# A change to a kernel

A Trainium2 kernel in Tile for eight cores. Each change is traced through the code before it is run; then its result is given, and at the end why.

## The inputs

From the reference program:

~~~python
D_MODEL = 1024
BATCH = 1
SEQ = 1024
DEPTH = 1
HEAD_DIM = 64
N_Q_HEADS = 8
N_KV_HEADS = 2
ATTN_WIDTH = N_Q_HEADS * HEAD_DIM
KV_WIDTH = N_KV_HEADS * HEAD_DIM
CONV_WIDTH = D_MODEL - ATTN_WIDTH
MIX_WIDTH = ATTN_WIDTH + CONV_WIDTH
CONV_KERNEL = 31
WINDOW = 128
BLOCK = 128
ROPE_THETA = 10000.0
EPS = 1e-6
IN_WIDTH = ATTN_WIDTH + 2 * KV_WIDTH + ATTN_WIDTH + 2 * CONV_WIDTH + CONV_WIDTH
kernel_name = "hybrid_swa_sink_conformer_adaln"
_drawn_inputs = setup_float32
def setup_float32(seed: int = 0) -> dict:
    key = jax.random.key(0)
    ks = jax.random.split(key, 16)
    f32 = jnp.float32
    n = lambda k, shape, s: jax.random.normal(k, shape, f32) * s
    return {
        "x": n(ks[0], (BATCH, SEQ, D_MODEL), 1.0),
        "c": n(ks[1], (BATCH, D_MODEL), 1.0),
        "w_ada": n(ks[2], (DEPTH, D_MODEL, 3 * D_MODEL), 0.5 * D_MODEL ** -0.5),
        "b_ada": n(ks[3], (DEPTH, 3 * D_MODEL), 0.02),
        "norm_w": 1.0 + n(ks[4], (DEPTH, D_MODEL), 0.02),
        "w_in": n(ks[5], (DEPTH, D_MODEL, IN_WIDTH), D_MODEL ** -0.5),
        "q_norm_w": 1.0 + n(ks[6], (DEPTH, HEAD_DIM), 0.02),
        "k_norm_w": 1.0 + n(ks[7], (DEPTH, HEAD_DIM), 0.02),
        "sinks": n(ks[8], (DEPTH, N_Q_HEADS), 0.5),
        "conv_w": n(ks[9], (DEPTH, CONV_KERNEL, CONV_WIDTH), CONV_KERNEL ** -0.5),
        "conv_b": n(ks[10], (DEPTH, CONV_WIDTH), 0.02),
        "ln_w": 1.0 + n(ks[11], (DEPTH, CONV_WIDTH), 0.02),
        "ln_b": n(ks[12], (DEPTH, CONV_WIDTH), 0.02),
        "w_out": n(ks[13], (DEPTH, MIX_WIDTH, D_MODEL), MIX_WIDTH ** -0.5),
    }
def setup_float32(seed=0):
    import zlib
    import numpy as np
    out = dict(_drawn_inputs(seed))
    spreads = {}
    factors = {'b_ada': 7.04,
     'norm_w': 8.0,
     'q_norm_w': 8.0,
     'k_norm_w': 8.0,
     'sinks': 64.0,
     'conv_b': 26.486,
     'ln_w': 39.335,
     'ln_b': 40.595}
    for name, (base, spread) in spreads.items():
        noise = np.random.default_rng([zlib.crc32(name.encode()), seed]).standard_normal(out[name].shape)
        drawn = base * np.exp(spread * noise) if base else spread * noise
        out[name] = __import__('jax').numpy.asarray(drawn.astype(out[name].dtype))
    for name, factor in factors.items():
        out[name] = (out[name] * factor).astype(out[name].dtype)
    return out
def setup_inputs():
    return {k: jnp.asarray(v).astype(jnp.bfloat16) for k, v in setup_float32(0).items()}
~~~

## The kernel

This version passes the check below.

~~~python
import contextlib
import numpy as np
import ml_dtypes
from concourse import bass, mybir
from concourse.libnrt import PhysicalAddress, get_dma_mask_from_physical, logical_to_physical_core_id
F32 = mybir.dt.float32
F32R = mybir.dt.float32r
BF16 = mybir.dt.bfloat16
I32 = mybir.dt.int32
ACT = mybir.ActivationFunctionType
ALU = mybir.AluOpType
AX = mybir.AxisListType
S, D, DH = 1024, 1024, 64
KT = D // 128
CK = 31
EPS = 1e-6
NEG = -1.0e30
GROUPS = [list(range(8))]
BF = ml_dtypes.bfloat16
def input_shard_spec():
    return {
        "w_ada": (None, ("core_a", "core_b", "hbm"), None),
        "c": (None, ("core_a", "core_b", "hbm")),
    }
def _tables():
    inv = 10000.0 ** (-np.arange(0, DH, 2, dtype=np.float32) / DH)
    ang = np.arange(S, dtype=np.float32)[:, None] * inv[None, :]
    cs = np.zeros((S, 128), np.float32)
    cs[:, 0:32] = cs[:, 32:64] = np.cos(ang)
    cs[:, 64:96] = -np.sin(ang)
    cs[:, 96:128] = np.sin(ang)
    qi = np.arange(128)[:, None]
    kj = np.arange(256)[None, :]
    dist = qi + 128 - kj
    ok = (dist >= 0) & (dist < 128)
    m = np.where(ok, 0.0, NEG).astype(np.float32)
    m0 = np.where(ok & (kj >= 128), 0.0, NEG).astype(np.float32)
    tab = np.zeros((8, 128, 256), np.float32)
    flg = np.zeros((8, 128, 4), np.float32)
    masks = np.zeros((8, 128, 2, 256), np.float32)
    for c in range(8):
        rg, g = c // 2, c % 2
        for b in range(2):
            tab[c, :, b * 128 : b * 128 + 128] = cs[rg * 256 + b * 128 : rg * 256 + b * 128 + 128]
        flg[c, :, 0] = 0.0 if rg == 0 else 1.0
        flg[c, :, 1] = 1.0 - g
        flg[c, :, 2] = g
        masks[c, :, 0] = m0 if rg == 0 else m
        masks[c, :, 1] = m
    return tab.reshape(8 * 128, 256), flg.reshape(8 * 128, 4), masks.reshape(8 * 128, 512).astype(BF)
class _InOrder:
    def __init__(self, tc, eng):
        self.tc, self.eng, self.prev = tc, eng, None
    def add(self, i):
        if self.prev is not None:
            self.tc.add_manual_dep(
                i.ins, self.prev.ins.name,
                mybir.DependencyInfo(mybir.DependencyClass.NoSync, mybir.DependencyReason.DATA), reason="issue order",
            )
        self.prev = i
        return i
    def __getattr__(self, name):
        call = getattr(self.eng, name)
        return lambda *a, **k: self.add(call(*a, **k))
def _route(arm, rank):
    me = arm.logical % 8
    base = arm.logical - me
    node = arm.node_id_4
    src = logical_to_physical_core_id(arm.logical, node)
    dst = logical_to_physical_core_id(base + rank, node)
    pa = PhysicalAddress.from_phys(dst, node_id=node)
    mask = get_dma_mask_from_physical(src, dst)
    return dict(pid=pa.pnc, routing_id=pa.rid, dma_engine_mask=mask), bin(mask).count("1")
def kernel(tc, ins, outs):
    nc = tc.nc
    V, SC, G, PE, SY = engines = [_InOrder(tc, e) for e in (nc.vector, nc.scalar, nc.gpsimd, nc.tensor, nc.sync)]
    tab_np, flg_np, mask_np = _tables()
    tab_d = nc.inline_tensor(tab_np, name="percore")
    flg_d = nc.inline_tensor(flg_np, name="flagtab")
    mask_d = nc.inline_tensor(mask_np, name="masktab")
    id_d = nc.inline_tensor(np.eye(128).astype(BF), name="identtab")
    pid = nc.partition_id()
    g = pid % 2
    oth = (pid + 1) % 2
    rg2 = (pid // 2) * 2
    x = ins["x"][0]
    w_in = ins["w_in"][0]
    w_out = ins["w_out"][0]
    w_ada = ins["w_ada"][0]
    out = outs[0][0]
    wcols = w_out.rearrange("k (c f) -> k c f", c=2)
    xcols = x.rearrange("k (c f) -> k c f", c=2)
    def after(dma, other):
        tc.add_manual_dep(
            dma.ins, other.ins.name,
            mybir.DependencyInfo(mybir.DependencyClass.Sync, mybir.DependencyReason.DATA), reason="hold bulk load",
        )
    with contextlib.ExitStack() as st:
        sb = st.enter_context(tc.sbuf_pool(name="sb", bufs=1))
        ps = st.enter_context(tc.psum_pool(name="ps", bufs=1))
        def T(shape, dt, name):
            return sb.tile(shape, dt, name=name)
        def B(bank, shape, name, dt=F32):
            return ps.tile(shape, dt, tag=f"b{bank}", name=name)
        cvec = T([128, 1], BF16, "cvec")
        ident = T([128, 128], BF16, "ident")
        wada = T([128, 2 * D], BF16, "wada")
        wadg = T([128, D], BF16, "wadg")
        xx = T([128, 3, D], BF16, "xx")
        vec = T([4 * KT, 128], BF16, "vec")
        lvec = T([6, 128], BF16, "lvec")
        cwn = T([CK, 256], BF16, "cwn")
        tab = T([128, 256], F32, "tab")
        flg = T([128, 4], F32, "flg")
        mask = T([128, 2, 256], BF16, "mask")
        wqk = T([128, 5, DH], BF16, "wqk")
        snk = T([128, 4], BF16, "snk")
        wqkv = T([128, KT, 384], BF16, "wqkv")
        wu = [T([128, KT, 256], BF16, f"wu{i}") for i in range(2)]
        wga = T([128, KT, 256], BF16, "wga")
        wgb = T([128, KT, 256], BF16, "wgb")
        wo = T([128, 2, 4, 512], BF16, "wo")
        xh = T([128, 2, 512], BF16, "xh")
        win_v = w_in.rearrange("(k p) c -> p k c", p=128)
        tiny = T([128, 1], F32, "tiny")
        mhalf = T([128, 5], F32, "mhalf")
        V.memset(mhalf[:], -0.5)
        G.dma_start(out=vec[3 * KT : 4 * KT, :], in_=ins["norm_w"][0].rearrange("(k p) -> k p", p=128))
        G.dma_start(out=ident[:], in_=id_d[:, :])
        SY.dma_start(out=wada[:, 0:D], in_=w_ada[:, 0:D])
        SC.dma_start(out=cvec[:], in_=ins["c"][0].rearrange("(p k) -> p k", k=1))
        SC.dma_start(out=wada[:, D : 2 * D], in_=w_ada[:, D : 2 * D])
        SC.activation(out=tiny[:], in_=mhalf[:, 0:1], func=ACT.Tanh)
        SC.dma_start(out=vec[0 : 3 * KT, :], in_=ins["b_ada"][0].rearrange("(k p) -> k p", p=128))
        for b in (1, 2):
            SY.dma_start(out=xx[:, b, :], in_=x[bass.ds((rg2 + b - 1) * 128, 128), :])
        for i in range(2):
            SY.dma_start(out=wqkv[:, 4 * i : 4 * i + 4, 0:256], in_=win_v[:, 4 * i : 4 * i + 4, bass.ds(g * 256, 256)])
        G.dma_start(out=cwn[:], in_=ins["conv_w"][0][:, bass.ds(g * 256, 256)])
        G.dma_start(out=flg[:], in_=flg_d[bass.ds(pid * 128, 128), :])
        onesf = T([128, 128], F32, "onesf")
        ones = T([128, 1], BF16, "ones")
        warm = T([128, 512], BF16, "warm")
        V.memset(warm[:], 0.0)
        V.memset(onesf[:], 1.0)
        V.memset(ones[:], 1.0)
        pw = B(0, [128, 512], "pw")
        def dummy(n):
            for _ in range(n):
                PE.matmul(out=pw[:], lhsT=warm[:, 0:128], rhs=warm[:], start=True, stop=True)
        dummy(8)
        every = [T([128, 2, 8, 256], BF16, f"every{b}") for b in range(2)]
        amine = T([128, 16], F32, "amine")
        aall = T([128, 8, 16], F32, "aall")
        gmine = T([128, 8], F32, "gmine")
        gall = T([128, 8, 8], F32, "gall")
        stm = [T([128, 2], F32, f"stm{b}") for b in range(2)]
        sto = [T([128, 2], F32, f"sto{b}") for b in range(2)]
        mix = [T([128, 4, 128], BF16, f"mix{b}") for b in range(2)]
        oto = [T([128, 4, 128], BF16, f"oth{b}") for b in range(2)]
        kvt = T([128, 384], BF16, "kvt")
        kvh = T([128, 192], BF16, "kvh")
        zt = T([128, 2, 30], BF16, "zt")
        zh = T([128, 2, 30], BF16, "zh")
        cc = st.enter_context(
            tc.collective(
                replica_groups=GROUPS, sems=19,
                shared_outs=[t[:] for t in (aall, gall, *sto, *oto, kvh, zh, *every)],
            )
        )
        sem_a, sem_s, sem_m, sem_h, sem_e = cc.sems[0], cc.sems[1:3], cc.sems[3:5], cc.sems[5:7], [[cc.sems[7 + 4 * b + 2 * c : 9 + 4 * b + 2 * c] for c in range(2)] for b in range(2)]
        sem_l = cc.sems[15:17]
        sem_g = cc.sems[17]
        sem_c = cc.sems[18]
        def pair_send(dst, src, sem):
            for arm in tc.SwitchCoreId([mybir.EngineType.Pool], n=128):
                r, cnt = _route(arm, (arm.logical % 8) ^ 1)
                cc.remote_dma(dst, src, remote_sem=sem, **r)
                cc.wait_inc(sem, cnt, acquire=[dst])
        def halo_send(parts, src_parts, sem, whole):
            for arm in tc.SwitchCoreId([mybir.EngineType.Pool], n=128):
                me = arm.logical % 8
                r, cnt = _route(arm, (me + 2) % 8)
                assert cnt in (8, 16)
                if cnt == 16:
                    cc.remote_dma(whole[0], whole[1], remote_sem=sem, **r)
                else:
                    for dst, src in zip(parts, src_parts):
                        cc.remote_dma(dst, src, remote_sem=sem, **r)
                cc.wait_inc(sem, 16, acquire=[whole[0]])
        cth = T([128, 1], F32, "cth")
        cact = T([128, 1], BF16, "cact")
        SC.activation(out=cth[:], in_=cvec[:], func=ACT.Tanh, scale=0.5)
        V.scalar_tensor_tensor(out=cact[:], in0=cth[:], scalar=1.0, in1=cvec[:], op0=ALU.add, op1=ALU.mult)
        ss = T([128, 3, 2], F32, "ss")
        rx = T([128, 3], F32, "rx")
        xn = T([128, 3, D], BF16, "xn")
        xT = T([128, KT, 256], BF16, "xT")
        hT = T([128, KT, 256], BF16, "hT")
        sq = T([128, 3, D], BF16, "sqx")
        vT = T([128, 4 * KT], F32, "vT")
        ada = T([128, 16], F32, "ada")
        lT = T([128, 6], F32, "lT")
        cw = T([128, 2, 32], BF16, "cw")
        cwf = T([128, 2, CK], F32, "cwf")
        id64 = T([128, 64], BF16, "id64")
        psm = B(1, [128, 104], "psm", BF16)
        pada = B(2, [128, 16], "pada")
        def sumsq(b):
            SC.activation(out=sq[:, b, 0:512], in_=xx[:, b, 0:512], func=ACT.Square, accum_out=ss[:, b, 0:1])
            V.tensor_tensor_reduce(
                out=sq[:, b, 512:D], in0=xx[:, b, 512:D], in1=xx[:, b, 512:D], scale=1.0, scalar=D * EPS,
                op0=ALU.mult, op1=ALU.add, accum_out=ss[:, b, 1:2],
            )
        def ss_add(b):
            V.tensor_tensor(out=ss[:, b, 0:1], in0=ss[:, b, 0:1], in1=ss[:, b, 1:2], op=ALU.add)
        def power(b):
            G.tensor_tensor(out=rx[:, b : b + 1], in0=ss[:, b, 0:1], in1=mhalf[:, 0:1], op=ALU.pow)
        def norm(b):
            V.tensor_scalar(out=xn[:, b, :], in0=xx[:, b, :], scalar1=rx[:, b : b + 1], scalar2=32.0, op0=ALU.mult, op1=ALU.mult)
        def transp(b):
            pts = [B((3, 4)[b - 1], [128, KT, 128], "ptx", BF16)] if b == 1 else [B(4 + h, [128, KT // 2, 128], "ptx", BF16) for h in range(2)]
            n = KT // len(pts)
            for k in range(KT):
                PE.transpose(out=pts[k // n][:, k % n, :], in_=xn[:, b, k * 128 : k * 128 + 128], identity=ident[:])
            return pts
        V.tensor_tensor(out=id64[:], in0=ident[:, 0:64], in1=ident[:, 64:128], op=ALU.add)
        for j in range(8):
            PE.matmul(out=pada[:, j : j + 1], lhsT=wada[:, j * 128 : j * 128 + 128], rhs=cact[:], start=True, stop=True)
        PE.transpose(out=psm[:, 64:96], in_=vec[:], identity=ident[0 : 4 * KT, 0 : 4 * KT])
        for j in range(8, 16):
            mv_last = PE.matmul(out=pada[:, j : j + 1], lhsT=wada[:, j * 128 : j * 128 + 128], rhs=cact[:], start=True, stop=True)
        sumsq(1)
        V.tensor_scalar(out=vT[:, 0:24], in0=psm[:, 64:88], scalar1=0.125, scalar2=None, op0=ALU.mult)
        V.tensor_copy(out=vT[:, 24:32], in_=psm[:, 88:96])
        nwT = vT[:, 24:32]
        ss_add(1)
        power(1)
        held = V.scalar_tensor_tensor(out=amine[:], in0=pada[:], scalar=0.5, in1=vT[:, 0:16], op0=ALU.mult, op1=ALU.add)
        cc.remote_dma_broadcast_einops(aall[:], amine[:], remote_sem=sem_a, repeat="R p f -> S p R f")
        G.add(cc.last_trigger)
        cc.wait_inc(sem_a, 16, acquire=[aall[:]])
        dummy(8)
        sumsq(2)
        ss_add(2)
        norm(1)
        px1 = transp(1)
        power(2)
        norm(2)
        px2 = transp(2)
        for ct in range(2):
            PE.transpose(out=psm[:, 32 * ct : 32 * ct + CK], in_=cwn[:, ct * 128 : ct * 128 + 128], identity=ident[0:CK, 0:CK])
        SC.copy(out=xT[:, :, 0:128], in_=px1[0][:])
        s1 = T([128, KT], F32, "s1")
        V.tensor_reduce(out=ada[:], in_=aall[:].rearrange("p r j -> p j r"), axis=AX.X, op=ALU.add)
        V.scalar_tensor_tensor(out=s1[:], in0=ada[:, 8:16], scalar=1.0, in1=nwT, op0=ALU.add, op1=ALU.mult)
        V.tensor_copy(out=xT[:, 0:4, 128:256], in_=px2[0][:])
        SC.copy(out=xT[:, 4:8, 128:256], in_=px2[1][:])
        dg = T([128, 2, CK, 64], BF16, "dg")
        def diag(ct, a, e):
            n = e - a
            G.tensor_tensor(
                out=dg[:, ct, a:e, :], in0=id64[:].unsqueeze(1).broadcast_to([128, n, 64]),
                in1=cw[:, ct, a:e].unsqueeze(2).broadcast_to([128, n, 64]), op=ALU.mult,
            )
        def gate_send():
            pgv = B(3, [128, 8], "pgv")
            for j in range(8):
                PE.matmul(out=pgv[:, j : j + 1], lhsT=wadg[:, j * 128 : j * 128 + 128], rhs=cact[:], start=True, stop=True)
            done = V.scalar_tensor_tensor(out=gmine[:], in0=pgv[:], scalar=0.5, in1=vT[:, 16:24], op0=ALU.mult, op1=ALU.add)
            cc.remote_dma_broadcast_einops(gall[:], gmine[:], remote_sem=sem_g, repeat="R p f -> S p R f")
            G.add(cc.last_trigger)
            cc.wait_inc(sem_g, 16, acquire=[gall[:]])
            return done
        def diag_act(ct, a, e):
            for k in range(a, e):
                SC.activation(out=dg[:, ct, k, :], in_=id64[:], func=ACT.Copy, scale=cwf[:, ct, k : k + 1])
        def cw_ready():
            V.tensor_copy(out=cwf[:], in_=cw[:, :, 0:CK])
        for i in range(2):
            d0 = SY.dma_start(out=wqkv[:, :, 256 + i * 64 : 320 + i * 64], in_=win_v[:, :, bass.ds(g * 64 + 512 + i * 128, 64)])
            after(d0, held)
        for j, nm in ((0, "conv_b"), (2, "ln_w"), (4, "ln_b")):
            SY.dma_start(
                out=lvec[j : j + 2, :].rearrange("r (c q) -> r c q", c=2),
                in_=ins[nm][0][bass.ds(g * 256, 256)].rearrange("(c r q) -> r c q", c=2, r=2),
            )
        SY.dma_start(out=wqk[:, 0:4, :], in_=ins["q_norm_w"][0:1, :].broadcast_to([4, DH]).partition_broadcast(128))
        SY.dma_start(out=wqk[:, 4, :], in_=ins["k_norm_w"][0].partition_broadcast(128))
        SY.dma_start(out=tab[:], in_=tab_d[bass.ds(pid * 128, 128), :])
        SY.dma_start(out=wu[1][:], in_=win_v[:, :, bass.ds(g * 256 + 1792, 256)])
        SY.dma_start(out=wu[0][:], in_=win_v[:, :, bass.ds(g * 256 + 1280, 256)])
        SY.dma_start(out=wadg[:], in_=w_ada[:, 2 * D : 3 * D])
        SY.dma_start(out=mask[:].rearrange("p a b -> p (a b)"), in_=mask_d[bass.ds(pid * 128, 128), :])
        SY.dma_start(out=snk[:], in_=ins["sinks"][0][bass.ds(g * 4, 4)].partition_broadcast(128))
        SY.dma_start(out=wga[:], in_=win_v[:, :, bass.ds(g * 256 + 768, 256)])
        SY.dma_start(out=wgb[:], in_=win_v[:, :, bass.ds(g * 256 + 2304, 256)])
        def load_wo(i, other=None):
            for o, idx in ((0, g), (1, oth)):
                for ct in range(2):
                    if i < 2 and ct:
                        continue
                    n, row = (128, idx * 256 + i * 128) if i < 2 else (64, idx * 256 + 512 + ct * 128 + (i - 2) * 64)
                    d = SY.dma_start(
                        out=wo[ct * 64 : ct * 64 + n, o, i, :].rearrange("p (c f) -> p c f", c=2),
                        in_=wcols[bass.ds(row, n), :, bass.ds(g * 256, 256)],
                    )
                    if other is not None:
                        after(d, other)
                        other = None
        def late_loads(other):
            load_wo(0, other)
            load_wo(1)
            load_wo(2)
            load_wo(3)
            for b in range(2):
                SY.dma_start(
                    out=xh[:, b, :].rearrange("p (c f) -> p c f", c=2), in_=xcols[bass.ds(rg2 * 128 + b * 128, 128), :, bass.ds(g * 256, 256)],
                )
        pq = {1: B(6, [128, 256], "pq1"), 2: B(7, [128, 256], "pq2")}
        pkv = B(0, [128, 2, 128], "pkv")
        V.tensor_scalar(
            out=cw[:, :, 0:CK], in0=psm[:, 0:64].rearrange("p (c k) -> p c k", c=2)[:, :, 0:CK], scalar1=0.5, scalar2=None, op0=ALU.mult
        )
        diag(0, 0, 16)
        for k in range(KT):
            V.tensor_scalar(out=hT[:, k, :], in0=xT[:, k, :], scalar1=s1[:, k : k + 1], scalar2=ada[:, k : k + 1], op0=ALU.mult, op1=ALU.add)
            for b in (1, 2):
                PE.matmul(out=pq[b][:], lhsT=hT[:, k, b * 128 - 128 : b * 128], rhs=wqkv[:, k, 0:256], start=k == 0, stop=k == KT - 1)
        PE.transpose(out=psm[:, 96:102], in_=lvec[:], identity=ident[0:6, 0:6])
        V.tensor_copy(out=lT[:], in_=psm[:, 96:102])
        cw_ready()
        for b in range(2):
            for k in range(KT):
                PE.matmul(out=pkv[:, b, :], lhsT=hT[:, k, b * 128 : b * 128 + 128], rhs=wqkv[:, k, 256:384], start=k == 0, stop=k == KT - 1)
        gsum = T([128, 8], F32, "gsum")
        gs = T([128, 2, 2], F32, "gs")
        gt = T([128, 2, 2], F32, "gt")
        gdg = T([128, 4, 128], F32, "gdg")
        gbc = T([128, 512], F32, "gbc")
        qT = T([128, 2, 2, 128], BF16, "qT")
        R = {}
        def rope(name, src, n, w, tabs):
            d = R[name] = {k: T([128, n, DH], F32, f"{k}{name}") for k in ("sq", "tw", "ra", "rb")}
            d.update({k: T([128, n], F32, f"{k}{name}") for k in ("rs", "ry")})
            d["rot"] = T([128, n, DH] if n == 4 else [128, n, 2, DH], BF16, f"rot{name}")
            d.update(src=src, n=n, w=w, tabs=tabs)
        for b in (1, 2):
            rope(
                b, pq[b][:].rearrange("p (h d) -> p h d", h=4), 4, wqk[:, 0:4, :],
                lambda a, w, b=b: tab[:, b * 128 - 128 + a : b * 128 - 128 + a + w].unsqueeze(1).broadcast_to([128, 4, w]),
            )
        rope(
            "k", pkv[:, :, 0:DH], 2, wqk[:, 4:5, :].broadcast_to([128, 2, DH]),
            lambda a, w: tab[:].rearrange("p (b f) -> p b f", b=2)[:, :, a : a + w],
        )
        def rope_sq(b):
            SC.activation(out=R[b]["sq"][:], in_=R[b]["src"], func=ACT.Square)
            if b == "k":
                for i in range(2):
                    SC.copy(out=kvt[:, 320 - 64 * i : 384 - 64 * i], in_=pkv[:, i, DH:128])
        def rope_eps(b):
            V.tensor_scalar(out=R[b]["rs"][:], in0=R[b]["rs"][:], scalar1=DH * EPS, scalar2=None, op0=ALU.add)
        def rope_pow(b):
            d = R[b]
            G.tensor_tensor(out=d["ry"][:], in0=d["rs"][:], in1=mhalf[:, 0 : d["n"]], op=ALU.pow)
        def rope_read(b):
            d = R[b]
            tw, tb = d["tw"], d["tabs"]
            V.tensor_tensor(out=tw[:], in0=d["src"], in1=d["w"], op=ALU.mult)
        def rope_sum(b):
            d = R[b]
            V.tensor_reduce(out=d["rs"][:], in_=d["sq"][:], axis=AX.X, op=ALU.add)
        def rope_mul(b):
            d = R[b]
            tw, ra, rb, tb = d["tw"], d["ra"], d["rb"], d["tabs"]
            E = G if b == 1 else V
            E.tensor_tensor(out=ra[:], in0=tw[:], in1=tb(0, 64), op=ALU.mult)
            E.tensor_tensor(out=rb[:, :, 0:32], in0=tw[:, :, 32:64], in1=tb(64, 32), op=ALU.mult)
            E.tensor_tensor(out=rb[:, :, 32:64], in0=tw[:, :, 0:32], in1=tb(96, 32), op=ALU.mult)
        def rope_add(b):
            d = R[b]
            V.tensor_tensor(out=d["ra"][:], in0=d["ra"][:], in1=d["rb"][:], op=ALU.add)
        def rope_end(b):
            d = R[b]
            if b == "k":
                V.tensor_tensor(
                    out=d["rot"][:], in0=d["ra"][:].unsqueeze(2).broadcast_to([128, 2, 2, DH]),
                    in1=d["ry"][:].unsqueeze(2).unsqueeze(3).broadcast_to([128, 2, 2, DH]), op=ALU.mult,
                )
            else:
                V.tensor_tensor(out=d["rot"][:], in0=d["ra"][:], in1=d["ry"][:].unsqueeze(2).broadcast_to([128, 4, DH]), op=ALU.mult)
        def rope_transp(b):
            rot = R[b]["rot"]
            n = 2
            pt = B({"k": 7, 2: 6, 1: 6}[b], [128, n, 128], "ptq", BF16)
            for i in range(n):
                src = rot[:, i].rearrange("p a d -> p (a d)") if b == "k" else rot[:, 2 * i : 2 * i + 2, :].rearrange("p a d -> p (a d)")
                PE.transpose(out=pt[:, i, :], in_=src, identity=ident[:])
            (V.tensor_copy if b == 1 else SC.copy)(out=kvt[:, 0:256].rearrange("p (i f) -> p i f", i=2) if b == "k" else qT[:, b - 1], in_=pt[:])
        z = T([128, 2, 288], BF16, "z")
        pu = {}
        th = [T([128, 256], F32, f"th{i}") for i in range(2)]
        def proj_u(half, ct, bank):
            p = pu[half, ct] = B(bank, [128, 256], f"pu{half}{ct}")
            for k in range(KT):
                PE.matmul(
                    out=p[:], lhsT=wu[half][:, k, ct * 128 : ct * 128 + 128], rhs=hT[:, k, :], start=k == 0, stop=k == KT - 1
                )
            if half == 1:
                SC.activation(out=th[ct][:], in_=p[:], func=ACT.Tanh, scale=0.5)
        def glu(ct):
            V.scalar_tensor_tensor(out=z[:, ct, 30:286], in0=th[ct][:], scalar=1.0, in1=pu[0, ct][:], op0=ALU.add, op1=ALU.mult)
        sm = T([128, 2, 4, 258], F32, "sm")
        negsink = T([128, 4], F32, "negsink")
        A = {}
        def scores(b):
            d = A[b] = {k: T([128, 4], F32, f"{k}{b}") for k in ("negm", "den", "rden")}
            d["pb"] = T([128, 4, 258], BF16, f"pb{b}")
            d["pT"] = T([128, 4, 2, 128], BF16, f"pT{b}")
            d["psc"] = [B(e + 4 * (1 - b), [128, 2, 256], f"psc{e}") for e in range(2)]
            for i in range(2):
                for e in range(2):
                    lhsT = qT[e * 64 : e * 64 + 64, b, i, :]
                    if b:
                        PE.matmul(out=d["psc"][e][:, i, :], lhsT=lhsT, rhs=kvt[e * 64 : e * 64 + 64, 0:256], start=True, stop=True)
                        continue
                    for j, keys in enumerate((kvh, kvt)):
                        PE.matmul(
                            out=d["psc"][e][:, i, j * 128 : j * 128 + 128], lhsT=lhsT, rhs=keys[e * 64 : e * 64 + 64, 0:128], start=True, stop=True
                        )
        def smax(b, hs, mx=True, ex=True):
            d = A[b]
            negm, den, pb = d["negm"], d["den"], d["pb"]
            for h in hs:
                if mx:
                    smax_v(b, h)
                if ex:
                    SC.activation(out=pb[:, h, 0:257], in_=sm[:, b, h, 0:257], func=ACT.Exp, scale=-1.0, bias=negm[:, h : h + 1], accum_out=den[:, h : h + 1])
        def smax_v(b, h):
            d = A[b]
            negm = d["negm"]
            V.tensor_tensor_reduce(
                out=sm[:, b, h, 0:256], in0=d["psc"][h % 2][:, h // 2, :], in1=mask[:, b, :], scale=-8.0, scalar=negsink[:, h : h + 1],
                op0=ALU.add, op1=ALU.min, accum_out=negm[:, h : h + 1],
            )
        def soft(b, hs):
            d = A[b]
            hr = slice(hs[0], hs[-1] + 1)
            V.reciprocal(out=d["rden"][:, hr], in_=d["den"][:, hr])
            for h in hs:
                V.tensor_scalar(out=d["pb"][:, h, 0:256], in0=d["pb"][:, h, 0:256], scalar1=d["rden"][:, h : h + 1], scalar2=None, op0=ALU.mult)
        def ptrans_out(b):
            SC.copy(out=A[b]["pT"][:], in_=A[b]["ppt"][:])
        def ptrans(b):
            d = A[b]
            ppt = d["ppt"] = B(7, [128, 4, 2, 128], f"ppt{b}", BF16)
            for h in range(4):
                for q in range(2):
                    PE.transpose(out=ppt[:, h, q, :], in_=d["pb"][:, h, q * 128 : q * 128 + 128], identity=ident[:])
        def po_tile(b):
            A[b]["po"] = B((5, 6)[b], [128, 256], f"po{b}")
        def av(b, hs):
            d = A[b]
            vals = ((kvh[:, 128:192], kvt[:, 320:384]), (kvt[:, 320:384], kvt[:, 256:320]))
            po = d["po"][:, 0:256].rearrange("p (i f) -> p i f", i=2)
            for h in hs:
                i, e = h // 2, h % 2
                for q in range(2):
                    PE.matmul(out=po[e * 64 : e * 64 + 64, i, :], lhsT=vals[b][q], rhs=d["pT"][:, h, q, :], start=q == 0, stop=q == 1)
        zc = [T([128, 2, 128], BF16, f"zc{b}") for b in range(2)]
        zq = [T([128, 2, 128], BF16, f"zq{b}") for b in range(2)]
        pz = []
        def conv(b, k0=0, k1=CK):
            if not pz:
                pz.extend(B(2 + r, [128, 512], f"pz{r}") for r in range(2))
            for k in range(k0, k1):
                for ct in range(2):
                    for r in range(2):
                        PE.matmul(
                            out=pz[r][64 * ct : 64 * ct + 64, b * 128 : b * 128 + 128], lhsT=dg[64 * r : 64 * r + 64, ct, k, :],
                            rhs=z[64 * r : 64 * r + 64, ct, k + 128 * b : k + 128 * b + 128], start=k == 0, stop=k == CK - 1,
                            tile_position=(64 * r, 64 * ct), skip_group_check=True,
                        )
        def conv_out(b, *ops):
            c0 = b * 128
            for op in ops:
                if op == "a":
                    SC.activation(out=zc[b][:, 0, :], in_=pz[0][:, c0 : c0 + 128], func=ACT.Identity, bias=lT[:, 0:1])
                elif op == "A":
                    SC.activation(out=zq[b][:, 0, :], in_=zc[b][:, 0, :], func=ACT.Square)
                elif op == "e":
                    for r in range(2):
                        V.tensor_scalar(out=zc[b][:, r, :], in0=pz[r][:, c0 : c0 + 128], scalar1=lT[:, r : r + 1], scalar2=None, op0=ALU.add)
                elif op == "E":
                    V.tensor_tensor(out=zq[b][:], in0=zc[b][:], in1=zc[b][:], op=ALU.mult)
                elif op == "d":
                    V.tensor_scalar(out=zc[b][:, 1, :], in0=pz[1][:, c0 : c0 + 128], scalar1=lT[:, 1:2], scalar2=None, op0=ALU.add)
                else:
                    V.tensor_tensor(out=zq[b][:, 1, :], in0=zc[b][:, 1, :], in1=zc[b][:, 1, :], op=ALU.mult)
        def stats_out(b):
            pst = pstt[b]
            V.tensor_scalar(out=stm[b][:, 0:1], in0=pst[:, 0:1], scalar1=1.0 / 512, scalar2=None, op0=ALU.mult)
            V.tensor_scalar(out=stm[b][:, 1:2], in0=pst[:, 1:2], scalar1=1.0 / 512, scalar2=EPS / 2, op0=ALU.mult, op1=ALU.add)
        pstt = {}
        def stats(b, out=True):
            pst = pstt[b] = B((4, 7)[b], [128, 2], f"pst{b}")
            for q, src in ((0, zc[b]), (1, zq[b])):
                for r in range(2):
                    PE.matmul(out=pst[:, q : q + 1], lhsT=src[:, r, :], rhs=ones[:], start=r == 0, stop=r == 1)
            if out:
                stats_out(b)
        mv = [T([128, 2], F32, f"mv{b}") for b in range(2)]
        var = [T([128, 1], F32, f"var{b}") for b in range(2)]
        rl = [T([128, 1], F32, f"rl{b}") for b in range(2)]
        ldg = [T([128, 2, 128], F32, f"ldg{b}") for b in range(2)]
        zn = [T([128, 2, 128], F32, f"zn{b}") for b in range(2)]
        zl = [T([128, 2, 128], BF16, f"zl{b}") for b in range(2)]
        def ln_var(b, *steps):
            if 0 in steps:
                V.tensor_tensor(out=mv[b][:], in0=stm[b][:], in1=sto[b][:], op=ALU.add)
            if 1 in steps:
                V.scalar_tensor_tensor(out=var[b][:], in0=mv[b][:, 0:1], scalar=-1.0, in1=mv[b][:, 0:1], op0=ALU.mult, op1=ALU.mult)
            if 2 in steps:
                V.tensor_scalar(out=var[b][:], in0=var[b][:], scalar1=mv[b][:, 1:2], scalar2=EPS, op0=ALU.add, op1=ALU.max)
        def ln_pow(b):
            G.tensor_tensor(out=rl[b][:], in0=var[b][:], in1=mhalf[:, 0:1], op=ALU.pow)
        def ln_bcast(b, q):
            PE.matmul(
                out=pz[b][:, 256 + 128 * q : 384 + 128 * q], lhsT=onesf[:].bitcast(F32R), rhs=ldg[b][:, q, :].bitcast(F32R), start=True, stop=True, skip_group_check=True,
            )
            return pz[b][:, 256 + 128 * q : 384 + 128 * q].unsqueeze(1).broadcast_to([128, 2, 128])
        def ln_mean_diag(b):
            SC.activation(out=ldg[b][:, 0, :], in_=ident[:], func=ACT.Copy, scale=mv[b][:, 0:1])
        def ln_mean(b):
            V.tensor_tensor(out=zn[b][:], in0=zc[b][:], in1=ln_bcast(b, 0), op=ALU.subtract)
        def ln_rstd(b):
            V.tensor_scalar(out=ldg[b][:, 1, :], in0=ident[:], scalar1=rl[b][:], scalar2=None, op0=ALU.mult)
            V.tensor_tensor(out=zn[b][:], in0=zn[b][:], in1=ln_bcast(b, 1), op=ALU.mult)
        def ln_silu(b):
            for r in range(2):
                SC.activation(out=zl[b][:, r], in_=zn[b][:, r], func=ACT.Silu, scale=lT[:, 2 + r : 3 + r], bias=lT[:, 4 + r : 5 + r])
        def mix_conv(b):
            return V.tensor_tensor(out=mix[b][:, 2:4, :], in0=zl[b][:], in1=sg[b][:, 2:4, :], op=ALU.mult)
        sg = [T([128, 4, 128], F32, f"sg{b}") for b in range(2)]
        pgt = {}
        def gate(b, n, halves=(0, 1)):
            if b not in pgt:
                pgt[b] = B(1 - b, [128, 4, 128], f"pgt{b}")
            p = pgt[b]
            rows = slice(b * 128, b * 128 + 128)
            for i in halves:
                for k in range(KT):
                    if n == "a":
                        PE.matmul(out=p[:, i, :], lhsT=wga[:, k, i * 128 : i * 128 + 128], rhs=hT[:, k, rows], start=k == 0, stop=k == KT - 1)
                        continue
                    for ct in range(2):
                        c0 = ct * 128 + i * 64
                        PE.matmul(
                            out=p[64 * ct : 64 * ct + 64, 2 + i, :], lhsT=wgb[:, k, c0 : c0 + 64], rhs=hT[:, k, rows],
                            start=k == 0, stop=k == KT - 1, tile_position=(0, 64 * ct), skip_group_check=True,
                        )
        def silu(b):
            SC.activation(out=sg[b][:], in_=pgt[b][:], func=ACT.Silu)
        def mix_attn(b):
            V.tensor_tensor(
                out=mix[b][:, 0:2, :], in0=A[b]["po"][:, 0:256].rearrange("p (i f) -> p i f", i=2), in1=sg[b][:, 0:2, :], op=ALU.mult
            )
        def gate_diag():
            gv = gsum[:].rearrange("p (c g j) -> p c g j", c=2, g=2)
            V.tensor_scalar(out=gt[:], in0=gv[:, :, 0, :], scalar1=flg[:, 1:2], scalar2=None, op0=ALU.mult)
            V.scalar_tensor_tensor(out=gs[:], in0=gv[:, :, 1, :], scalar=flg[:, 2:3], in1=gt[:], op0=ALU.mult, op1=ALU.add)
            G.tensor_tensor(
                out=gdg[:], in0=ident[:].unsqueeze(1).broadcast_to([128, 4, 128]), in1=gs[:].rearrange("p c j -> p (c j)").unsqueeze(2).broadcast_to([128, 4, 128]), op=ALU.mult
            )
        gate_t = []
        def gate_out():
            pg = B(5, [128, 512], "pg")
            PE.matmul(out=pg[:], lhsT=onesf[:].bitcast(F32R), rhs=gdg[:].rearrange("p k c -> p (k c)").bitcast(F32R), start=True, stop=True)
            gate_t.append(pg)
        out_v = out.rearrange("(rg b p) (c g f) -> b p rg c g f", b=2, p=128, c=2, g=2)
        py = {}
        yg = [T([128, 512], F32, f"yg{b}") for b in range(2)]
        wog = T([128, 4, 512], BF16, "wog")
        def fold(i, e=G):
            e.tensor_tensor(out=wog[:, i, :], in0=wo[:, 1, i, :], in1=gbc[:], op=ALU.mult)
        def contract(b, o, parts):
            for c in range(2 if o else 1):
                cols = slice(c * 256, c * 256 + 256) if o else slice(0, 512)
                if (b, o, c) not in py:
                    bank = ((4, 3), (7, 6))[c][b] if o else 1 - b
                    py[b, o, c] = B(bank, [128, cols.stop - cols.start], f"py{b}{o}{c}")
                    if o:
                        PE.matmul(out=py[b, o, c][:], lhsT=ident[:], rhs=xh[:, b, cols], start=True, stop=False)
                for i in parts:
                    PE.matmul(
                        out=py[b, o, c][:], lhsT=(mix, oto)[o][b][:, i, :], rhs=wog[:, i, cols] if o else wo[:, 0, i, cols],
                        start=i == parts[0] and o == 0, stop=i == parts[-1],
                    )
        def residual_mul(b):
            V.tensor_tensor(out=yg[b][:], in0=py[b, 0, 0][:], in1=gbc[:], op=ALU.mult)
        def residual(b):
            for c in range(2):
                V.tensor_tensor(out=every[b][:, c, 0, :], in0=py[b, 1, c][:], in1=yg[b][:, c * 256 : c * 256 + 256], op=ALU.add)
        def finish(b, pair=()):
            q = nc.sync
            for arm in tc.SwitchCoreId([mybir.EngineType.Pool, mybir.EngineType.SP], n=128):
                rank = arm.logical % 8
                sent = []
                ev = every[b][:].rearrange("p c (rg g) f -> p c rg (g f)", g=2)
                if not rank:
                    own = q.dma_start(out=out_v[b][:, 0, :, 0], in_=every[b][:, :, 0, :])
                    if pair:
                        after(own, mixed)
                for c in range(2):
                    if rank:
                        r, cnt = _route(arm, 0)
                        cc.remote_dma(every[b][:, c, rank, :], every[b][:, c, 0, :], remote_sem=sem_e[b][c][min(rank // 2, 1)], local_sem=sem_l[b], **r)
                        sent.append(cnt)
                        continue
                    for part, ranks in enumerate((range(1, 2), range(2, 8))):
                        total = 0
                        for k in ranks:
                            src = logical_to_physical_core_id(arm.logical + k, arm.node_id_4)
                            dst = logical_to_physical_core_id(arm.logical, arm.node_id_4)
                            total += bin(get_dma_mask_from_physical(src, dst)).count("1")
                        cc.wait_inc(sem_e[b][c][part], total, acquire=[every[b][:, c, ranks[0] : ranks[-1] + 1, :]])
                        if part:
                            q.dma_start(out=out_v[b][:, 1:4, c].rearrange("p rg g f -> p rg (g f)"), in_=ev[:, c, 1:4])
                        else:
                            q.dma_start(out=out_v[b][:, 0, c, 1], in_=every[b][:, c, 1, :])
                for dst, src, sem in pair:
                    r, cnt = _route(arm, rank ^ 1)
                    cc.remote_dma(dst, src, remote_sem=sem, **r)
                    cc.wait_inc(sem, cnt, acquire=[dst])
                if rank and not b:
                    for l in sem_l:
                        cc.wait_inc(l, sum(sent), acquire_for_writing=[every[sem_l.index(l)][:, :, 0, :]], block_collective=True)
        F, L = 1, 0
        QF, QL = 2, 1
        diag(1, 0, 16)
        rope_read(QF)
        rope_read(QL)
        rope_sq(QF)
        rope_sq(QL)
        diag_act(0, 24, 28)
        proj_u(1, 0, 1)
        proj_u(0, 0, 4)
        rope_mul(QL)
        rope_mul(QF)
        rope_sum(QF)
        rope_eps(QF)
        rope_pow(QF)
        rope_read("k")
        rope_sq("k")
        rope_add(QF)
        diag(0, 16, 24)
        rope_mul("k")
        rope_sum(QL)
        rope_sum("k")
        rope_eps(QL)
        rope_eps("k")
        rope_pow("k")
        rope_pow(QL)
        rope_end(QF)
        rope_add("k")
        glu(0)
        diag_act(0, 28, CK)
        proj_u(1, 1, 2)
        rope_transp(QF)
        rope_end("k")
        diag_act(1, 24, 26)
        SC.activation(out=negsink[:], in_=snk[:], func=ACT.Copy, scale=-1.0)
        for b in range(2):
            SC.activation(out=sm[:, b, :, 256], in_=snk[:], func=ACT.Copy, scale=-1.0)
        diag(1, 16, 24)
        proj_u(0, 1, 5)
        rope_add(QL)
        rope_transp("k")
        halo_send((kvh[:, 0:96], kvh[:, 96:192]), (kvt[:, 128:224], kvt[:, 224:320]), sem_h[0], (kvh[:], kvt[:, 128:320]))
        diag_act(1, 26, CK)
        glu(1)
        V.tensor_copy(out=zt[:], in_=z[:, :, 256:286])
        halo_send((zh[:, 0, :], zh[:, 1, :]), (zt[:, 0, :], zt[:, 1, :]), sem_h[1], (zh[:], zt[:]))
        rope_end(QL)
        late_loads(gate_send())
        scores(F)
        conv(F, 0, 8)
        smax(F, (0, 1))
        rope_transp(QL)
        smax(F, (2,))
        conv(F, 8, 20)
        smax(F, (3,))
        scores(L)
        smax(L, (0, 1), ex=False)
        conv(F, 20, CK)
        conv_out(F, "a", "A")
        conv_out(F, "d", "D")
        smax(L, (0, 1), mx=False)
        V.tensor_scalar(out=z[:, :, 0:30], in0=zh[:], scalar1=flg[:, 0:1], scalar2=None, op0=ALU.mult)
        V.tensor_reduce(out=gsum[:], in_=gall[:].rearrange("p r j -> p j r"), axis=AX.X, op=ALU.add)
        gate(F, "a", (0,))
        stats(F)
        pair_send(sto[F][:], stm[F][:], sem_s[F])
        gate_diag()
        smax(L, (2, 3))
        SC.activation(out=tiny[:], in_=mhalf[:, 0:1], func=ACT.Silu)
        soft(F, (0, 1, 2, 3))
        gate(F, "a", (1,))
        conv(L, 0, 16)
        gate_out()
        conv(L, 16, CK)
        SC.copy(out=gbc[:], in_=gate_t[0][:])
        ln_var(F, 0, 1, 2)
        V.tensor_scalar(out=ldg[F][:, 0, :], in0=ident[:], scalar1=mv[F][:, 0:1], scalar2=None, op0=ALU.mult)
        ln_pow(F)
        ln_mean(F)
        ptrans(F)
        ptrans_out(F)
        ln_rstd(F)
        conv_out(L, "e", "E")
        gate(F, "b")
        ln_silu(F)
        stats(L)
        pair_send(sto[L][:], stm[L][:], sem_s[L])
        po_tile(F)
        av(F, (0, 1, 2, 3))
        fold(0)
        fold(1)
        fold(3, V)
        silu(F)
        mix_attn(F)
        mix_conv(F)
        pair_send(oto[F][:], mix[F][:], sem_m[F])
        gate(L, "a")
        gate(L, "b")
        silu(L)
        soft(L, (0, 1))
        ln_var(L, 0, 1, 2)
        V.tensor_scalar(out=ldg[L][:, 0, :], in0=ident[:], scalar1=mv[L][:, 0:1], scalar2=None, op0=ALU.mult)
        ln_pow(L)
        soft(L, (2, 3))
        ln_mean(L)
        ln_rstd(L)
        ptrans(L)
        ptrans_out(L)
        fold(2)
        contract(F, 1, ())
        contract(F, 0, (0, 1, 2, 3))
        ln_silu(L)
        residual_mul(F)
        po_tile(L)
        av(L, (0, 1, 2, 3))
        mixed = mix_conv(L)
        mix_attn(L)
        contract(F, 1, (0, 1, 2, 3))
        contract(L, 1, ())
        residual(F)
        contract(L, 0, (2, 3, 0, 1))
        finish(F, [(oto[L][:], mix[L][:], sem_m[L])])
        residual_mul(L)
        contract(L, 1, (0, 1, 2, 3))
        residual(L)
        finish(L)
~~~

## The check

Each version is built for the chip and then run in the instruction-level simulator with its race detector on. The run must end, and the outputs must be finite and agree with the reference within bounds. A version can fail by a data race, a semaphore race, a deadlock, NaN or inf, wrong values, a read of memory that it has not written, or a refusal by the build. The simulator fills memory that was never written with NaN and refuses most reads of bytes that still belong to an earlier tile. Tile gives a tile its slot at its first write; tiles of one tag take their slots in the order in which the code first writes them, while other ready work may be reordered; a deadlock over slots is found when the kernel is built.

## Change 1, to the kernel above

~~~diff
--- before.py
+++ after.py
@@ -280,17 +280,17 @@
         for i in range(2):
             d0 = SY.dma_start(out=wqkv[:, :, 256 + i * 64 : 320 + i * 64], in_=win_v[:, :, bass.ds(g * 64 + 512 + i * 128, 64)])
             after(d0, held)
+        SY.dma_start(out=wu[1][:], in_=win_v[:, :, bass.ds(g * 256 + 1792, 256)])
+        SY.dma_start(out=wqk[:, 0:4, :], in_=ins["q_norm_w"][0:1, :].broadcast_to([4, DH]).partition_broadcast(128))
+        SY.dma_start(out=wqk[:, 4, :], in_=ins["k_norm_w"][0].partition_broadcast(128))
+        SY.dma_start(out=tab[:], in_=tab_d[bass.ds(pid * 128, 128), :])
+        SY.dma_start(out=wu[0][:], in_=win_v[:, :, bass.ds(g * 256 + 1280, 256)])
+        SY.dma_start(out=wadg[:], in_=w_ada[:, 2 * D : 3 * D])
         for j, nm in ((0, "conv_b"), (2, "ln_w"), (4, "ln_b")):
             SY.dma_start(
                 out=lvec[j : j + 2, :].rearrange("r (c q) -> r c q", c=2),
                 in_=ins[nm][0][bass.ds(g * 256, 256)].rearrange("(c r q) -> r c q", c=2, r=2),
             )
-        SY.dma_start(out=wqk[:, 0:4, :], in_=ins["q_norm_w"][0:1, :].broadcast_to([4, DH]).partition_broadcast(128))
-        SY.dma_start(out=wqk[:, 4, :], in_=ins["k_norm_w"][0].partition_broadcast(128))
-        SY.dma_start(out=tab[:], in_=tab_d[bass.ds(pid * 128, 128), :])
-        SY.dma_start(out=wu[1][:], in_=win_v[:, :, bass.ds(g * 256 + 1792, 256)])
-        SY.dma_start(out=wu[0][:], in_=win_v[:, :, bass.ds(g * 256 + 1280, 256)])
-        SY.dma_start(out=wadg[:], in_=w_ada[:, 2 * D : 3 * D])
         SY.dma_start(out=mask[:].rearrange("p a b -> p (a b)"), in_=mask_d[bass.ds(pid * 128, 128), :])
         SY.dma_start(out=snk[:], in_=ins["sinks"][0][bass.ds(g * 4, 4)].partition_broadcast(128))
         SY.dma_start(out=wga[:], in_=win_v[:, :, bass.ds(g * 256 + 768, 256)])
@@ -327,8 +327,6 @@
             V.tensor_scalar(out=hT[:, k, :], in0=xT[:, k, :], scalar1=s1[:, k : k + 1], scalar2=ada[:, k : k + 1], op0=ALU.mult, op1=ALU.add)
             for b in (1, 2):
                 PE.matmul(out=pq[b][:], lhsT=hT[:, k, b * 128 - 128 : b * 128], rhs=wqkv[:, k, 0:256], start=k == 0, stop=k == KT - 1)
-        PE.transpose(out=psm[:, 96:102], in_=lvec[:], identity=ident[0:6, 0:6])
-        V.tensor_copy(out=lT[:], in_=psm[:, 96:102])
         cw_ready()
         for b in range(2):
             for k in range(KT):
@@ -451,7 +449,8 @@
             for h in hs:
                 V.tensor_scalar(out=d["pb"][:, h, 0:256], in0=d["pb"][:, h, 0:256], scalar1=d["rden"][:, h : h + 1], scalar2=None, op0=ALU.mult)
         def ptrans_out(b):
-            SC.copy(out=A[b]["pT"][:], in_=A[b]["ppt"][:])
+            SC.copy(out=A[b]["pT"][:, 0:2], in_=A[b]["ppt"][:, 0:2])
+            V.tensor_copy(out=A[b]["pT"][:, 2:4], in_=A[b]["ppt"][:, 2:4])
         def ptrans(b):
             d = A[b]
             ppt = d["ppt"] = B(7, [128, 4, 2, 128], f"ppt{b}", BF16)
@@ -535,7 +534,6 @@
         def ln_mean(b):
             V.tensor_tensor(out=zn[b][:], in0=zc[b][:], in1=ln_bcast(b, 0), op=ALU.subtract)
         def ln_rstd(b):
-            V.tensor_scalar(out=ldg[b][:, 1, :], in0=ident[:], scalar1=rl[b][:], scalar2=None, op0=ALU.mult)
             V.tensor_tensor(out=zn[b][:], in0=zn[b][:], in1=ln_bcast(b, 1), op=ALU.mult)
         def ln_silu(b):
             for r in range(2):
@@ -675,87 +673,92 @@
             SC.activation(out=sm[:, b, :, 256], in_=snk[:], func=ACT.Copy, scale=-1.0)
         diag(1, 16, 24)
         proj_u(0, 1, 5)
-        rope_add(QL)
+        late_loads(gate_send())
         rope_transp("k")
         halo_send((kvh[:, 0:96], kvh[:, 96:192]), (kvt[:, 128:224], kvt[:, 224:320]), sem_h[0], (kvh[:], kvt[:, 128:320]))
         diag_act(1, 26, CK)
         glu(1)
         V.tensor_copy(out=zt[:], in_=z[:, :, 256:286])
         halo_send((zh[:, 0, :], zh[:, 1, :]), (zt[:, 0, :], zt[:, 1, :]), sem_h[1], (zh[:], zt[:]))
+        rope_add(QL)
+        conv(F, 0, 8)
+        scores(F)
         rope_end(QL)
-        late_loads(gate_send())
-        scores(F)
-        conv(F, 0, 8)
         smax(F, (0, 1))
+        PE.transpose(out=psm[:, 96:102], in_=lvec[:], identity=ident[0:6, 0:6])
+        V.tensor_copy(out=lT[:], in_=psm[:, 96:102])
+        conv(F, 8, 16)
         rope_transp(QL)
         smax(F, (2,))
-        conv(F, 8, 20)
+        conv(F, 16, CK)
         smax(F, (3,))
         scores(L)
-        smax(L, (0, 1), ex=False)
-        conv(F, 20, CK)
+        gate(F, "a", (0,))
         conv_out(F, "a", "A")
         conv_out(F, "d", "D")
-        smax(L, (0, 1), mx=False)
         V.tensor_scalar(out=z[:, :, 0:30], in0=zh[:], scalar1=flg[:, 0:1], scalar2=None, op0=ALU.mult)
+        smax(L, (0,))
         V.tensor_reduce(out=gsum[:], in_=gall[:].rearrange("p r j -> p j r"), axis=AX.X, op=ALU.add)
-        gate(F, "a", (0,))
         stats(F)
         pair_send(sto[F][:], stm[F][:], sem_s[F])
         gate_diag()
-        smax(L, (2, 3))
+        smax(L, (1, 2, 3))
         SC.activation(out=tiny[:], in_=mhalf[:, 0:1], func=ACT.Silu)
         soft(F, (0, 1, 2, 3))
+        conv(L, 0, 20)
+        gate_out()
+        conv(L, 20, CK)
         gate(F, "a", (1,))
-        conv(L, 0, 16)
-        gate_out()
-        conv(L, 16, CK)
-        SC.copy(out=gbc[:], in_=gate_t[0][:])
         ln_var(F, 0, 1, 2)
         V.tensor_scalar(out=ldg[F][:, 0, :], in0=ident[:], scalar1=mv[F][:, 0:1], scalar2=None, op0=ALU.mult)
         ln_pow(F)
+        conv_out(L, "d")
+        conv_out(L, "a", "A")
         ln_mean(F)
         ptrans(F)
+        SC.copy(out=gbc[:], in_=gate_t[0][:])
+        V.tensor_scalar(out=ldg[F][:, 1, :], in0=ident[:], scalar1=rl[F][:], scalar2=None, op0=ALU.mult)
+        conv_out(L, "D")
+        stats(L)
+        ln_rstd(F)
+        pair_send(sto[L][:], stm[L][:], sem_s[L])
+        gate(F, "b")
         ptrans_out(F)
-        ln_rstd(F)
-        conv_out(L, "e", "E")
-        gate(F, "b")
         ln_silu(F)
-        stats(L)
-        pair_send(sto[L][:], stm[L][:], sem_s[L])
         po_tile(F)
         av(F, (0, 1, 2, 3))
         fold(0)
         fold(1)
-        fold(3, V)
         silu(F)
+        soft(L, (0, 1))
         mix_attn(F)
+        soft(L, (2, 3))
         mix_conv(F)
         pair_send(oto[F][:], mix[F][:], sem_m[F])
-        gate(L, "a")
-        gate(L, "b")
-        silu(L)
-        soft(L, (0, 1))
+        contract(F, 0, (0, 1, 2, 3))
         ln_var(L, 0, 1, 2)
         V.tensor_scalar(out=ldg[L][:, 0, :], in0=ident[:], scalar1=mv[L][:, 0:1], scalar2=None, op0=ALU.mult)
         ln_pow(L)
-        soft(L, (2, 3))
+        fold(2)
+        fold(3, V)
         ln_mean(L)
+        V.tensor_scalar(out=ldg[L][:, 1, :], in0=ident[:], scalar1=rl[L][:], scalar2=None, op0=ALU.mult)
         ln_rstd(L)
+        gate(L, "a")
+        contract(F, 1, ())
+        residual_mul(F)
+        contract(F, 1, (0, 1, 3, 2))
+        gate(L, "b")
         ptrans(L)
         ptrans_out(L)
-        fold(2)
-        contract(F, 1, ())
-        contract(F, 0, (0, 1, 2, 3))
+        silu(L)
         ln_silu(L)
-        residual_mul(F)
+        residual(F)
         po_tile(L)
         av(L, (0, 1, 2, 3))
         mixed = mix_conv(L)
         mix_attn(L)
-        contract(F, 1, (0, 1, 2, 3))
         contract(L, 1, ())
-        residual(F)
         contract(L, 0, (2, 3, 0, 1))
         finish(F, [(oto[L][:], mix[L][:], sem_m[L])])
         residual_mul(L)
~~~

### Trace

1. The hunks, in the diff's order:
   - SY loads: `wu[1]`, `wqk`, `tab`, `wu[0]`, `wadg` now go ahead of the three `lvec` loads.
   - After the `hT` loop, `PE.transpose(out=psm[:, 96:102], in_=lvec[:] ...)` and the `lT` copy are removed. Tile `psm`, tag `b1`.
   - `ptrans_out`: one ScalarE copy becomes two halves, heads 0:2 on ScalarE and 2:4 on VectorE. Tag `b7`.
   - `ln_rstd`: the `ldg[b][:, 1, :]` write leaves the helper.
   - Tail: `gate_send`/`late_loads` move up, `conv(F, 0, 8)` goes before `scores(F)`, the `lvec` transpose and `lT` copy reappear after `smax(F, (0, 1))`, and the gate, stats, soft, fold and contract calls are reordered. Tags `b0` to `b7`, semaphores `sem_g`, `sem_h`, `sem_s`, `sem_m`.

2. SY loads. Does a consumer lose its producer? `lvec` rows 0:2, 2:4 and 4:6 are still all written by the loop over `j` before the transpose is traced, and `wadg` is loaded before `gate_send` is called. The `after(d0, held)` hold stays on the first load of the group. No byte loses its writer.

3. `ptrans_out`. `pT` is `[128, 4, 2, 128]` BF16, so `[:, 0:2]` and `[:, 2:4]` split the heads without a gap. VectorE may read PSUM and write SBUF, which is legal per the Trainium skill's "PSUM — Partial Sum Buffer". Both engines read one bank: can they collide there? That page says two different engines reading one bank and quadrant together do collide. Both reads are of the single tile `ppt`, and Tile serializes same-bank pairs of two engines within a tensor. Closed.

4. `ldg[b][:, 1, :]`. Who writes it before `ln_bcast(b, 1)`? For F, `V.tensor_scalar(out=ldg[F][:, 1, :] ... scalar1=rl[F][:]` comes after `ln_pow(F)` and before `ln_rstd(F)`. For L, the same line stands after `ln_mean(L)` and before `ln_rstd(L)`. Both halves are written under the same names.

5. The moved `lvec` transpose. Question: who else uses tag `b1` between the old place and the new one?
   `psm = B(1, [128, 104], "psm", BF16)` is the first `b1` tile. Its first write is `PE.transpose(out=psm[:, 64:96], in_=vec[:] ...)`. The pool is `tc.psum_pool(name="ps", bufs=1)`, so `b1` has one slot.
   Later `b1` tiles, in code order:
   - `proj_u(1, 0, 1)`: bank 1, tile `pu10`.
   - `scores(F)` with F = 1: `B(e + 4 * (1 - b), ...)` gives banks 0 and 1, so `psc1` is on `b1`.
   - `gate(L, "a")`: `B(1 - b)` = bank 1, tile `pgt0`.
   - `contract(L, 0, ...)`: bank 1.

6. The old order run by hand: `psm` written by the `vec` transpose, the two `cwn` transposes (columns 0:31 and 32:63), then the `lvec` transpose (96:102). It is read by the two `vT` ops, the `cw` op and the `lT` copy. All of these stood before `proj_u(1, 0, 1)`, so `psm` could be released and `pu10` could take the slot.

7. The new order run by hand on PE, which `_InOrder` chains with an edge from every instruction to its predecessor:
   - `vec` transpose, `cwn` transposes (`psm`),
   - `pq` and `pkv` matmuls,
   - `proj_u(1, 0, 1)`, k = 0: first write of `pu10`, needs the `b1` slot,
   - `proj_u(0, 0, 4)`, `proj_u(1, 1, 2)`, `proj_u(0, 1, 5)`, the pgv matmuls, `conv(F, 0, 8)`, `scores(F)`,
   - then `PE.transpose(out=psm[:, 96:102], ...)`.
   `psm` is released only after all its accessors, and these include that last transpose and `V.tensor_copy(out=lT[:], in_=psm[:, 96:102])`.

8. Could something let `pu10` in sooner? The slot count is one, so there is no second buffer. Could the scheduler hoist the transpose above `proj_u`? `self.tc.add_manual_dep(i.ins, self.prev.ins.name, ...)` makes each PE instruction depend on the preceding one in code order, so the `lvec` transpose cannot precede the first `pu10` matmul. Does `psm` get a fresh tile at the new place? No new `B(1, ...)` call is made; the name `psm` still refers to the old tile. The cycle is: `pu10` k = 0 waits for the release of `psm`, the release waits for the `lvec` transpose, and the transpose waits through the PE chain for `pu10` k = 0.

9. `psc1` in `scores(F)` would stand in the same cycle a little later, since it too is traced before the transpose. It is met second.

10. Other bank tags, briefly.
    - `b3`: `pgv` is read into `gmine` on VectorE before `conv(F, 0, 8)` opens `pz1`; `pz1` is last read by F's `ln_bcast` and L's `d`, before `contract(F, 1, ())` takes bank 3.
    - `b0`: `psc0` of F is drained by `smax(F, (3,))` before `gate(F, "a", (0,))`; `pgt1` is drained by `silu(F)` before `contract(F, 0, ...)`.
    - `b4`: `psc0` of L is drained by `smax(L, ...)` before `stats(L)`.
    - `b5`: `psc1` of L is drained by `smax(L, (1, 2, 3))` before `gate_out`, and `pg` by the `gbc` copy before `po_tile(L)` is written.
    - `b7`: `pst1` is drained in `stats(F)` before `ptrans(F)`; `ppt1` by both copies before `ptrans(L)`.
    - `b6`: `po1` is drained by `mix_attn(F)` before `contract(F, 1, ())`.

11. Values in the rest. `conv(F, ...)` starts at z column 128 and ends at 285, so `zh` is not needed for it; `conv(L, ...)` still follows the `z[:, :, 0:30]` write. `lT` is written before `conv_out(F, "a", "A")` in code. For `contract(F, 1, (0, 1, 3, 2))` the accumulation opens with the `xh` matmul and stops at part 2; `fold(2)` and `fold(3, V)` stand before it. These close.

12. Weighing. Only step 7 leaves a fault, and it does not depend on timing: one slot, a fixed PE order, and a last access of the old tile behind the first write of the new one. The forecast is a deadlock over slot `b1`, found while the kernel is built, before any value or race could be examined.

Verdict before the run: it deadlocks (chance of passing: 2 in 100).

### Result

The version deadlocked.

~~~text
concourse.bass_interp.DeadlockException: Deadlock detected!
Tile pu10_389 (needed by I-390, InstMatmult from kernel.py::64) is waiting for a slot of tag 'b1' of pool 'ps' (bufs=1); all of that tag's slots are held by psm_195.
If the tiles on a line above must be live at the same time, raise bufs= for their tag or give some of them another tag.
Core 0, ins I-391, InstMatmult from kernel.py::64 deadlocked waiting for instruction I-390, InstMatmult from kernel.py::64 to start in instruction I-391
Core 0, ins I-392, InstMatmult from kernel.py::64 deadlocked waiting for instruction I-391, InstMatmult from kernel.py::64 to start in instruction I-392
Core 0, ins I-401, InstMatmult from kernel.py::64 deadlocked waiting for instruction I-400, InstMatmult from kernels/kernel.p
~~~

## Trying a fix

Steps 7 and 8 found it: `pu10_389`, needed by I-390, waits for the one `b1` slot held by `psm_195`, whose late `lvec` transpose sits behind it on PE. A separate tile on tag `b7`, between `ptq` and `pst1`, ends `psm` early.

~~~diff
--- before.py
+++ after.py
@@ -686,6 +686,7 @@
         rope_end(QL)
         smax(F, (0, 1))
-        PE.transpose(out=psm[:, 96:102], in_=lvec[:], identity=ident[0:6, 0:6])
-        V.tensor_copy(out=lT[:], in_=psm[:, 96:102])
+        plv = B(7, [128, 6], "plv", BF16)
+        PE.transpose(out=plv[:], in_=lvec[:], identity=ident[0:6, 0:6])
+        V.tensor_copy(out=lT[:], in_=plv[:])
         conv(F, 8, 16)
         rope_transp(QL)
~~~

The last use of `psm` becomes the `cw` op, ahead of `pu10`. On `b7`, `ptq` of `k` is drained by its `kvt` copy, which `scores(F)` needs anyway, and `pst1` is first written after `lT` is copied. Six BF16 columns fit a bank. The remaining risk is a race or second slot cycle among the reordered tail calls; the recount of banks and engine queues finds none. Chance of passing: 88 in 100.

The patched version was refused by the build.

~~~text
[INTERNAL_ERROR] [NCC_INLA001] Unhandled exception with message: === BIR verification failed ===
Reason: Instruction output is consumed by FP32r matmult I-1693 but is not rounded to FP32r
Instruction: I-1599
Opcode: TensorTensor
Instruction Source: (TensorTensor: I-1599)Source Kernel "test_kernel:timed_kernel"File "kernel.py",line 64
~~~

### A second try, on top of the first

The deadlock is gone; the first fault hid a refusal. FP32r matmult I-1693 reads an unrounded TensorTensor output, I-1599. Counting from `gate_diag`'s `gdg` product: `smax(L, (1, 2, 3))` 6, `tiny` 1, `soft(F)` 5, `conv(L, 0, 20)` 80, tile `pg` 1, then `gate_out`'s matmul: 94, which is 1693 - 1599. `gdg` is written as F32 and bitcast to F32R at the read. The kernel before the change has both lines and passes, so the reordered tail exposed them; likely the two now fall into one stretch that the build examines together. The read must match the dtype written. Reading F32 needs no rounding and asks no new output dtype of Pool. `ln_bcast` reads `ldg` and `onesf` by the same cast, so it is mended too.

~~~diff
--- before.py
+++ after.py
@@ -527,5 +527,5 @@
         def ln_bcast(b, q):
             PE.matmul(
-                out=pz[b][:, 256 + 128 * q : 384 + 128 * q], lhsT=onesf[:].bitcast(F32R), rhs=ldg[b][:, q, :].bitcast(F32R), start=True, stop=True, skip_group_check=True,
+                out=pz[b][:, 256 + 128 * q : 384 + 128 * q], lhsT=onesf[:], rhs=ldg[b][:, q, :], start=True, stop=True, skip_group_check=True,
             )
             return pz[b][:, 256 + 128 * q : 384 + 128 * q].unsqueeze(1).broadcast_to([128, 2, 128])
@@ -575,5 +575,5 @@
         def gate_out():
             pg = B(5, [128, 512], "pg")
-            PE.matmul(out=pg[:], lhsT=onesf[:].bitcast(F32R), rhs=gdg[:].rearrange("p k c -> p (k c)").bitcast(F32R), start=True, stop=True)
+            PE.matmul(out=pg[:], lhsT=onesf[:], rhs=gdg[:].rearrange("p k c -> p (k c)"), start=True, stop=True)
             gate_t.append(pg)
         out_v = out.rearrange("(rg b p) (c g f) -> b p rg c g f", b=2, p=128, c=2, g=2)
~~~

With both sites reading F32, no FP32r matmult is left for the build to question. The output of `gate_out` is still 512 F32 columns, one bank, and `ln_bcast` keeps its 128 columns; the values lose no precision. No tile or order changes, so the slots stand. What remains is that the refusal came before the simulator's verdict was shown, so a race in the reordered tail could still appear. Chance of passing: 83 in 100.

The patched version passed the check.

The pass confirms that the slot cycle and the FP32r refusal are both gone; it was not run on a chip. The patch cures both and keeps the reordering, but gives up FP32r in two matmul sites. "The read must match the dtype written" is too strong: a write rounded to FP32r would also answer the message. Only one producer was named, so the `ln_bcast` hunk is unproven, as is "the reordered tail exposed them". The guess that the two "now fall into one stretch" is unproven too: in the code `gate_diag` and `gate_out` stand between the same two `pair_send` calls, those for `sto[F]` and `sto[L]`, before and after the change.

## Why change 1 failed

Tile releases a tile only after all its accessors, and tag `b1` has one buffer. Before the change, every use of `psm` was traced ahead of `proj_u(1, 0, 1)`, so the fixed PE order and the release agreed.

The second fault has its own rule, as the build's refusal puts it: a TensorTensor output that an FP32r matmult consumes has to be rounded to FP32r. A bitcast at the read changes only how the bytes are named; it does not round what `G.tensor_tensor` wrote as F32. Either the producer rounds or the matmul reads F32, and the last try chose the second. The kernel before the change has the same pair of lines and was accepted. The runs do not show what protected it, nor which moved line ended that.

On a chip. The build stops while the instructions are being ordered, so no program exists and nothing reaches a chip.

The trace in hindsight. The forecast of a deadlock was right. Step 7 decided it, with step 8 closing the escapes.

Step 2 is incomplete in "The `after(d0, held)` hold stays on the first load of the group": the loop `for i in range(2)` holds the second `wqkv` load as well. Step 10 is false in "`psc0` of F is drained by `smax(F, (3,))`": head 3 reads `psc[3 % 2]`, which is `psc1`; `psc0` is last read by head 2 in `smax(F, (2,))`. Neither touches the finding.

Step 9's second wait, `psc1` behind `psm`, was not run; the patched version lacks it, since `psm` is finished earlier. The patched version keeps the order and the banks that steps 10 and 11 argue about, and it passed. The trace did not examine the dtype with which `gate_out` reads `gdg`, where the hidden refusal lay, so step 12 is too strong in "Only step 7 leaves a fault".

To carry over. When a change moves a late use of a PSUM tile, list the other tiles of its tag that are first written between the old and new place. With one buffer, such a tile closes a cycle when the moved use must wait for that tile's first write, as it does here through the fixed PE order. A deadlock found in the build can hide a later refusal, so check also that what an FP32r matmul reads was rounded by its producer.
